# A change to a kernel

A Trainium2 kernel in raw Bass. Each change is traced through the code before it is run; then its result is given, and at the end why.

## The inputs

From the reference program:

~~~python
D_MODEL = 1024
BATCH = 1
SEQ = 512
DEPTH = 1
HEAD_DIM = 64
HEADS_PER_GROUP = 4
DILATED_GROUPS = ((128, 1), (512, 4), (2048, 16))
N_GROUPS = len(DILATED_GROUPS)
N_ATTN_HEADS = N_GROUPS * HEADS_PER_GROUP
ATTN_WIDTH = N_ATTN_HEADS * HEAD_DIM
ATTN_OUT_WIDTH = HEADS_PER_GROUP * HEAD_DIM
ROT_DIM = HEAD_DIM // 4
ROPE_THETA = 500000.0
BLOCK = 128
POOL_WINDOWS = (2, 4, 8, 16)
POOL_GROUP_WIDTH = 128
POOL_WIDTH = len(POOL_WINDOWS) * POOL_GROUP_WIDTH
N_BRANCHES = 2
IN_WIDTH = 3 * ATTN_WIDTH + POOL_WIDTH + N_BRANCHES * D_MODEL
D_FF = 2816
RMS_EPS = 1e-6
DEPTH_2 = 2
CHUNK = 64
N_MIXERS = 2
N_HEADS = 16
HEAD_DIM_2 = D_MODEL // N_HEADS
IDX_HEADS = 8
IDX_DIM = 64
TOPK_MAX = 256
Q_BLOCK = 128
ROPE_THETA_2 = 10000.0
SSM_GROUP = 16
N_GROUPS_2 = D_MODEL // SSM_GROUP
SSM_STATE = 64
CONV_W = 3
EPS = 1e-6
NEG = -1e30
N_ATTN = (DEPTH_2 + 1) // 2
N_SSM = DEPTH_2 // 2
IN_COLS = 3 * D_MODEL + IDX_HEADS * IDX_DIM + IDX_DIM + IDX_HEADS
def setup_inputs(seed=0):
    out = dict(first_inputs(seed))
    for name, value in second_inputs(seed + 1).items():
        if name != "x":
            out[name + "_2"] = value
    return out
def setup_inputs(seed=0):
    import zlib
    import numpy as np
    out = dict(_drawn_inputs(seed))
    spreads = {}
    factors = {'ffn1_norm': 5.332,
     'mix_norm': 5.013,
     'pool_scale': 5.573,
     'ffn2_norm': 6.749,
     'norm_mix_2': 8.0,
     'norm_ffn_2': 6.393,
     'attn_q_gain_2': 8.0,
     'attn_k_gain_2': 8.0,
     'ssm_a_re_2': 64.0,
     'ssm_a_im_2': 35.64,
     'ssm_log_dt_2': 43.32,
     'ssm_b_re_2': 46.888,
     'ssm_b_im_2': 48.896,
     'ssm_c_re_2': 46.64,
     'ssm_c_im_2': 51.92,
     'ffn_conv_b_2': 6.872}
    for name, (base, spread) in spreads.items():
        noise = np.random.default_rng([zlib.crc32(name.encode()), seed]).standard_normal(out[name].shape)
        drawn = base * np.exp(spread * noise) if base else spread * noise
        out[name] = __import__('jax').numpy.asarray(drawn.astype(out[name].dtype))
    for name, factor in factors.items():
        out[name] = (out[name] * factor).astype(out[name].dtype)
    return out
~~~

## The kernel

This version passes the check below. Parts that the changes do not touch are left out, as marked.

~~~python
from contextlib import ExitStack
import numpy as np
import concourse.bass as bass
from concourse import mybir
F32 = mybir.dt.float32
I32 = mybir.dt.int32
ALU = mybir.AluOpType
ACT = mybir.ActivationFunctionType
AX = mybir.AxisListType
P = 128
T = 512
D = 1024
KC = D // P
F = 2816
FC = F // P
NB = T // P
EPS = 1e-6
RING = 4
# ... lines 19 to 23 left out
HALF = T // 2
# ... lines 25 to 33 left out
TOPK = min(256, T // 4)
ROUNDS = TOPK // 8
# ... lines 36 to 41 left out
CONST = {}
def shape_constants():
# ... lines 44 to 61 left out
    cos, sin = np.ones((P, T)), np.zeros((P, T))
# ... lines 63 to 71 left out
    first = band & (kj >= P)
# ... lines 73 to 101 left out
VROWS = {}
VTILES = 6
def vector_rows():
    at = 0
# ... lines 106 to 116 left out
def vector_columns(inputs):
    rows = np.zeros((VTILES * P, P), np.float32)
    def put(at, x):
        x = np.asarray(x).reshape(-1, P)
        rows[at:at + x.shape[0]] = x
# ... lines 122 to 127 left out
    for name in ("attn_q_gain_2", "attn_k_gain_2"):
        gain = np.asarray(inputs[name]).reshape(2, HD // 2)
        put(VROWS[name], np.tile(gain, (2, 1)))
        put(VROWS[name + " swapped"], np.tile(gain[::-1], (2, 1)))
# ... lines 132 to 152 left out
def ffn_events(k):
# ... lines 154 to 156 left out
    for q in range(KC // 2):
        events += [("down", q, name) for name in ("P1", "P6", "P7", "P5", "slot0", "slot1", "P2", "P4", "P3")]
# ... lines 159 to 168 left out
COPIES0 = running([FC + (KC // 2 if k in STRASSEN_DOWN else 0) for k in range(4)])
IN_COPIES0 = running([len(x) * (NP - 1) for x in INNER])
QUADS0 = running([Q_UP[k] + (KC // 2 * Q_DOWN if k in STRASSEN_DOWN else 0) for k in range(4)])
# ... lines 172 to 178 stand in the diff
          ("ffn3", FFN_SLOTS[3], FFN_TILES[3])]
SLOT0, TILE0 = {}, {}
_n = _e = 0
# ... lines 182 to 188 left out
def slot_frees():
    frees = {}
    def put(n, e):
        frees[n] = e
# ... lines 193 to 210 left out
    for s in range(6 + 8):
        put(n + s, e + 7 * s + 7)
    n, e = n + 14, e + 7 * 14
    for s in range(2):
        put(n + s, e + 2 * s + 2)
    n, e = n + 2, e + 4
    for s in range(3):
        put(n + s, e + 16)
    n, e = n + 3, e + 16
    for s in range(4):
        put(n + s, e + 7 * s + 7)
    n, e = SLOT0["mix2"], TILE0["mix2"]
    put(n, e + 2)
    put(n + 1, e + 4)
    put(n + 2, e + 5)
    n, e = n + 3, e + 6
# ... lines 227 to 235 stand in the diff
        put(n + s, e + 7 * s + 7)
    n, e = SLOT0["ssm"], TILE0["ssm"]
    for w in range(2):
        put(n + w, e + GLU["plain", 1, w])
    for b in range(1, 4):
        for w in range(2):
            put(n + 2 * b + w, e + GLU[b, w, "P3"])
# ... lines 243 to 253 left out
def build(nc, a, out, stop=None):
    ctx = ExitStack()
    with ctx:
        def sb(name, shape, dt=F32):
            return ctx.enter_context(nc.sbuf_tensor(name, shape, dt))
        def sem(name):
            return ctx.enter_context(nc.semaphore(name))
        xT = sb("xT", [P, KC, T])
        hT = sb("hT", [P, KC, T])
# ... lines 263 to 269 left out
        sq = sb("sq", [P, 2, T])
# ... lines 271 to 273 left out
        act_t = sb("act_t", [P, 4, T])
        phase = sb("phase", [P, 24576])
        extra = sb("extra", [P, 3 * P])
        ps = ctx.enter_context(nc.psum_tensor("ps", [P, 8, T], F32))
        def C(name, rows=P):
            lo, hi = CONST[name]
            return const[0:rows, lo:hi]
# ... lines 281 to 299 left out
        u2 = sb("u2", [P, 2, HALF])
# ... lines 301 to 361 left out
        w_loaded = [sem(f"w_loaded{i}") for i in range(RING)]
        tile_done = sem("tile_done")
# ... lines 364 to 380 left out
        cond_done = sem("cond_done")
        ada_step = sem("ada_step")
        mod_done = sem("mod_done")
# ... lines 384 to 395 stand in the diff
        o_copied = sem("first_output_products_copied")
        o_quad = sem("output_quadrant_steps")
        s_scores = sem("scores1")
        s_soft = sem("soft1")
        s_sum = sem("sum1")
# ... lines 401 to 430 left out
        def slot_wait(pe, n):
            pe.wait_ge(w_loaded[n % RING], 16 * (n // RING + 1))
        def load_slot(sp, n, src, dst_cols=None):
            if n >= RING:
                sp.wait_ge(tile_done, FREES[n - RING])
            _, c, w = src.shape
            dst = ring[:, n % RING, 0:c * w].rearrange("p (c w) -> p c w", c=c)
            sp.dma_start(dst, src).then_inc(w_loaded[n % RING], 16)
# ... lines 439 to 461 left out
        def wtile(n, c, chunks, lo, hi):
            width = {KC: WCOL, FC // 2: WCOL}[chunks]
            return ring[:, n % RING, c * width + lo:c * width + hi]
        def h_before(norm):
            return KC * (norm - (norm > 3))
        def down_pe(pe, k, after_half=None):
# ... lines 468 to 470 left out
            for q in range(4):
                for s in range(2):
                    slot_wait(pe, nd + 2 * q + s)
# ... lines 474 to 490 left out
        def up_blocks(n):
            x = ring[:, n % RING, 0:SLOT_W].rearrange("p (j c x) -> p j c x", j=2, c=KC // 2)
            return x[:, 0, :, 0:P], x[:, 1, :, 0:P], x[:, 0, :, P:], x[:, 1, :, P:]
# ... lines 494 to 496 left out
        def mixes(n, chunks):
            x = ring[:, n % RING, SLOT_W:].rearrange("p (s c x) -> p s c x", s=3, c=KC // 2)
            return x[:, 0, 0:chunks], x[:, 1, 0:chunks], x[:, 2, 0:chunks]
        def left_of(blocks, sums):
            a11, a12, a21, a22 = blocks
            s1, s2, s4 = sums
            return {"P1": a11, "P2": a12, "P3": s4, "P4": a22, "P5": s1, "P6": s2, "P7": a21}
        COMBINED_AT = {"P5": 1, "P6": 2, "P7": 3, "P3": 4}
        def combine(pool, i, blocks, sums):
            a11, a12, a21, a22 = blocks
            s1, s2, s4 = sums
            pool.tensor_tensor(s1, a21, a22, ALU.add).then_inc(combined, 1)
            pool.wait_ge(combined, i + 1)
            pool.tensor_tensor(s2, s1, a11, ALU.subtract).then_inc(combined, 1)
            pool.tensor_tensor(a21, a11, a21, ALU.subtract).then_inc(combined, 1)
            pool.wait_ge(combined, i + 2)
            pool.tensor_tensor(s4, a12, s2, ALU.subtract).then_inc(combined, 1)
# ... lines 514 to 519 left out
        def combine_pool(pool, k):
            n0, e0 = SLOT0[f"ffn{k}"], TILE0[f"ffn{k}"]
            for p in range(NP):
                for w in range(2):
                    n = n0 + 2 * p + w
                    pool.wait_ge(w_loaded[n % RING], 16 * (n // RING + 1))
# ... lines 526 to 540 left out
        T1_AT, T2_AT, T3_AT, T4_AT = 1, 2, 3, 4
        MIXED_OF = {"P5": T1_AT, "P6": T2_AT, "P7": T3_AT, "P4": T4_AT}
        def h_mix_dve(dve, k):
            i, h0 = 4 * k, h_before(NORM_OF_FFN[k])
            lo, hi = slice(0, KC // 2), slice(KC // 2, KC)
            b11, b12, b21, b22 = (hT[:, c, t * HALF:(t + 1) * HALF] for c in (lo, hi) for t in range(2))
            t1, t2, t4 = (hx[:, s] for s in range(3))
# ... lines 548 to 568 left out
        def h_inner_mix(dve, k, w, name):
            b11, b12, b21, b22 = inner_right(w)
            t1, t2, t4 = inner_sums(k, w)[0]
# ... lines 572 to 587 left out
        def h_inner_last_pool(pool, k):
            b11, b12, b21, b22 = inner_right(4)
            t1, t2, t4 = inner_sums(k, 4)[0]
# ... lines 591 to 598 left out
        def strassen_up_pe(pe, k):
            n0, e0 = SLOT0[f"ffn{k}"], TILE0[f"ffn{k}"]
            norm, h0 = NORM_OF_FFN[k], h_before(NORM_OF_FFN[k])
            right = {"P1": lambda c: hT[:, c, 0:HALF], "P2": lambda c: hT[:, KC // 2 + c, 0:HALF],
# ... lines 603 to 605 left out
            def inner(p, w, name):
                b11, b12, b21, b22 = inner_right(w)
                t1, t2, t4 = inner_sums(k, w)[0]
                tokens = {"P1": b11, "P2": b21, "P3": b22, "P4": t4, "P5": t1, "P6": t2, "P7": b12}[name]
                left = left_of(inner_left(k, p, w), inner_sums(k, w)[1])[name]
# ... lines 611 to 639 left out
            for p in range(NP):
                bank_of["P4"] = 0 if p else 2
                for w, name in pair_steps(k, p):
# ... lines 643 to 666 left out
                    left = left_of(up_blocks(n), mixes(n, KC // 2))[name]
# ... lines 668 to 674 left out
        def strassen_down_pe(pe, k, between=None):
            n0 = SLOT0[f"ffn{k}"] + FC
            x0 = KC * NORM_OF_FFN[k]
            def right(name, r):
                b11, b12, b21, b22 = (gT[:, (4 * r + j) * HALF:(4 * r + j + 1) * HALF] for j in range(4))
                return {"P1": b11, "P2": b21, "P3": b22, "P4": gx(r, 2), "P5": gx(r, 0), "P6": gx(r, 1), "P7": b12}[name]
            for q in range(KC // 2):
                bank_of = {name: 4 * (q % 2) + b for name, b in
                           (("P1", 0), ("P2", 0), ("P6", 1), ("P7", 2), ("P4", 2), ("P5", 3), ("P3", 3))}
                for half, names in enumerate((("P1", "P6", "P7", "P5"), ("P2", "P4", "P3"))):
                    for g, (lo, hi) in enumerate(GROUPS):
# ... lines 686 to 688 left out
                        for name in names:
# ... lines 690 to 715 left out
                            left = left_of(down_blocks(n, hi - lo), mixes(n, hi - lo))[name]
# ... lines 717 to 852 left out
        def strassen_silu_act(act, k, after=lambda p: None):
# ... lines 854 to 897 left out
        def strassen_silu_dve(dve, k, after=lambda p: None):
# ... lines 899 to 936 left out
        def strassen_down_act(act, k, after=lambda q: None):
# ... lines 938 to 946 left out
        def strassen_residual_dve(dve, k, factor, add=None):
# ... lines 948 to 1024 left out
        def residual_dve(dve, n, tile, bank_of, factor, after=None, squares=True):
# ... lines 1026 to 1040 left out
        def sum_columns(pe, src, at, first, last, step=1, moving=None):
# ... lines 1042 to 1166 left out
        def shift_act(act, n, first, shift, after=None):
# ... lines 1168 to 1209 left out
        def out_combine_pool(pool, at, n, q, steps=range(4)):
# ... lines 1211 to 1226 left out
        def out_mix_dve(dve, at, c, b11, b12, b21, b22, t1, t2, t4, steps=range(4)):
# ... lines 1228 to 1317 left out
        def swap_halves_act(act, dst, src, signal):
            for part in range(4):
                to, of = part * 32, (part ^ 1) * 32
                act.activation(dst[to:to + 32], src[of:of + 32], ACT.Copy).then_inc(signal, 1)
# ... lines 1322 to 1324 left out
        PRODUCTS = ("P1", "P6", "P7", "P5", "P2", "P4", "P3")
# ... lines 1326 to 1383 left out
            def gemm(out, n, t, src, chunks=KC, first=None):
                for c in range(chunks):
                    if first is not None:
                        first(c)
                    mm = pe.matmul(out, wtile(n, c, KC, t * P, (t + 1) * P), src(c),
                                   start=(c == 0), stop=(c == chunks - 1))
                mm.then_inc(tile_done, 1)
# ... lines 1391 to 1575 left out
        def mix1_act(act):
# ... lines 1577 to 1584 left out
            def first(s, bank):
# ... lines 1586 to 1648 left out
        def mix1_dve(dve):
            lo, hi = slice(0, KC // 2), slice(KC // 2, KC)
            b11, b12, b21, b22 = (hT[:, c, t * HALF:(t + 1) * HALF] for c in (lo, hi) for t in range(2))
            t1, t2, t3, t4 = (token_mix[:, n] for n in range(4))
# ... lines 1653 to 1659 left out
            def quad_step(s, step, banks, c12, c21, c22):
                u = u2[:, s % 2, :]
                dve.wait_ge(tile_done, e1 + E_SLOTS + 7 * s + (2, 3, 4, 6, 7)[step - 1])
                if step == 1:
                    dve.wait_ge(m_copied, s + 1)
                    ins = dve.tensor_tensor(u, u, ps[:, banks[1], 0:HALF], ALU.add)
                elif step == 2:
                    dve.wait_ge(m_quad, 5 * s + 1)
                    ins = dve.tensor_tensor(c22, u, ps[:, banks[2], 0:HALF], ALU.add)
                elif step == 3:
                    dve.wait_ge(m_quad, 5 * s + 2)
                    ins = dve.tensor_tensor(c22, c22, ps[:, banks[3], 0:HALF], ALU.add)
                elif step == 4:
                    ins = dve.tensor_tensor(c21, u, ps[:, banks[2], 0:HALF], ALU.add)
                else:
                    ins = dve.tensor_tensor(c12, u, ps[:, banks[3], 0:HALF], ALU.add)
# ... lines 1676 to 1683 left out
                dve.tensor_tensor(out, of(x), of(C("cos")), ALU.mult).then_inc(roped, 1)
                dve.wait_ge(swapped, 4 * (t + 1))
                dve.tensor_tensor(turned, turned, C("sin"), ALU.mult).then_inc(roped, 1)
                dve.wait_ge(roped, 3 * t + 2)
                dve.tensor_tensor(out, out, of(turned), ALU.add).then_inc(roped, 1)
            for s in range(6):
                base = 4 if s % 2 == 0 else 0
                banks = (base, base + 1, base + 2, base + 3)
                c12, c21, c22 = (projected[s % 2][:, j * HALF:(j + 1) * HALF] for j in (1, 2, 3))
# ... lines 1693 to 1788 left out
            for m in range(KC):
# ... lines 1790 to 1792 left out
                dve.tensor_tensor(act_t[:, m % 2, :], ps[:, m % 2, :], gates[KC + m], ALU.mult).then_inc(s_merge, 1)
# ... lines 1794 to 1810 left out
        def mix1_pool(pool):
            for s in range(6 + 8):
                n = n1 + 3 + s
                a11, a12, a21, a22 = up_blocks(n)
                s1w, s2w, s4w = mixes(n, KC // 2)
                pool.wait_ge(w_loaded[n % RING], 16 * (n // RING + 1))
                pool.tensor_tensor(s1w, a21, a22, ALU.add).then_inc(m_combined, 1)
                pool.wait_ge(m_combined, 4 * s + 1)
                pool.tensor_tensor(s2w, s1w, a11, ALU.subtract).then_inc(m_combined, 1)
                pool.tensor_tensor(a21, a11, a21, ALU.subtract).then_inc(m_combined, 1)
                pool.wait_ge(m_combined, 4 * s + 2)
                pool.tensor_tensor(s4w, a12, s2w, ALU.subtract).then_inc(m_combined, 1)
# ... lines 1823 to 1886 left out
        def tables_act(act):
            act.wait_ge(s_ang, 8)
            act.activation(C("sin"), C("cos"), ACT.Sin, scale=C("half_sign")).then_inc(s_sin, 1)
            act.activation(C("cos"), C("cos"), ACT.Abs).then_inc(s_sin, 1)
            act.wait_ge(s_sin, 2)
            act.activation(C("cos"), C("cos"), ACT.Sin, bias=C("half_pi"), scale=-1.0).then_inc(s_sin, 1)
        r2 = Region()
        qk2 = r2.take(16 * T).rearrange("p (j t) -> p j t", j=16)
        v2 = r2.take(NB * D).rearrange("p (i d) -> p i d", i=NB)
        r_index = r2.at
        index_qk = r2.take(5 * T)
        iqk = index_qk.rearrange("p (j t) -> p j t", j=5)
        score = r2.take(SALL)
        work = r2.take(SALL)
# ... lines 1901 to 1906 stand in the diff
        nm2 = r2.take(6)
        sum2 = r2.take(6)
        r_gained = r2.at
        gained = [r2.take(T) for _ in range(4)]
        out_mix2 = phase[:, r_gained:r_gained + 3 * (KC // 2) * HALF].rearrange("p (s c t) -> p s c t", s=3, c=KC // 2)
        assert r_gained + 3 * (KC // 2) * HALF <= 24576
        def heads_right(name, c):
            return {"P1": qk2[:, c, 0:HALF], "P2": qk2[:, KC // 2 + c, 0:HALF],
# ... lines 1915 to 1922 stand in the diff
        assert V_DONE[-1] == 12
        FILLERS = [*range(1, 9), *range(10, 18), *range(19, 27)]
        rbuf = (acc, rs)
        weight_rows = sq[0:IDX, 0, :]
        evac2 = sem("proj2_evacuated")
# ... lines 1928 to 1930 left out
        s_hlog = sem("head_logarithms")
        roped2 = sem("index_roped")
        s_logit = sem("index_logits")
# ... lines 1934 to 1938 left out
        s_ss = sem("head_squares")
        s_hroot = sem("head_inverse_roots")
        s_hn = sem("head_norms")
        s_hswap = sem("head_halves_swapped")
        s_hrope = sem("head_roped")
# ... lines 1944 to 1953 left out
        def mix2_loads(sp):
            w = feat(a["attn_w_in_2"][0])
            for s in range(2):
                load_slot(sp, n2 + s, w[:, :, 3 * D + s * WCOL:3 * D + (s + 1) * WCOL])
            load_slot(sp, n2 + 2, w[:, :, 3 * D + IDX * HD:3 * D + IDX * HD + HD + IDX])
            for s in (8, 9, 10, *range(8), 11):
                load_slot(sp, n2 + (3 + s - 8 if 8 <= s < 11 else 6 + s if s < 8 else 14), w[:, :, s * WCOL:(s + 1) * WCOL])
            wo = feat(a["attn_w_out_2"][0])
            for s in range(4):
# ... lines 1963 to 1968 stand in the diff
            hn = h_before(4)
            def gemm(out, n, t, src, first=None):
                for c in range(KC):
                    if first is not None:
                        first(c)
                    mm = pe.matmul(out, wtile(n, c, KC, t * P, (t + 1) * P), src(c),
                                   start=(c == 0), stop=(c == KC - 1))
                mm.then_inc(tile_done, 1)
            for t in range(4):
                if t % 2 == 0:
                    slot_wait(pe, n2 + t // 2)
                gemm(ps[:, t, :], n2 + t // 2, t % 2, lambda c: hT[:, c, :],
                     first=(lambda c: pe.wait_ge(h_ready, hn + c + 1)) if t == 0 else None)
            slot_wait(pe, n2 + 2)
            pe.wait_ge(swapped2, 4 * 2)
            wk = ring[:, (n2 + 2) % RING, 0:KC * (HD + IDX)].rearrange("p (c w) -> p c w", c=KC)
# ... lines 1985 to 1993 left out
            def v_half(half):
                k, part = half // 2, half % 2
                s, i = k // 4, k % 4
                if part == 0:
                    if i == 0:
                        slot_wait(pe, n2 + 3 + s)
                    if k < 3:
                        pe.wait_ge(swapped2, 4 * (3 + k))
                    else:
                        pe.wait_ge(evac2, C2_V if k == 3 else C2_V + k - 3)
# ... lines 2004 to 2015 left out
            for y, (i, x) in enumerate(LOGITS):
                if y >= 4:
                    pe.wait_ge(s_relu, y - 3)
                rows_of = slice((x % 2) * HD, (x % 2 + 1) * HD)
                pe.matmul(ps[:, 4 + y % 4, 0:(i + 1) * P], iqk[rows_of, x // 2, i * P:(i + 1) * P],
                          iqk[rows_of, 4, 0:(i + 1) * P], start=True, stop=True).then_inc(s_logit, 1)
                for _ in range(V_HALVES[y]):
                    v_half(half)
# ... lines 2024 to 2056 stand in the diff
                n = FILLERS.index(st)
                i, c = 1 + n // KC, n % KC
                if c == 0:
                    pe.wait_ge(evac2, C2_V3 + i)
                mm = pe.matmul(ps[:, 7, 0:256], hT[:, c, i * P:(i + 1) * P], wtile(n2 + 14, c, KC, 0, 256),
                               start=(c == 0), stop=(c == KC - 1))
# ... lines 2063 to 2068 stand in the diff
                    if i == 0:
                        pe.wait_ge(s_hn, 9 + pair)
                    if u >= 2:
                        pe.wait_ge(s_mask2, 3 * (u - 2) + 2)
# ... lines 2073 to 2077 left out
                filler(st)
                if 2 <= st < NU2 + 2:
                    u, (pair, i) = st - 2, UNITS2[st - 2]
# ... lines 2081 to 2089 left out
                if st >= 3:
# ... lines 2091 to 2095 left out
                    if pair == 6:
                        pe.wait_ge(evac2, C2_V3 + 4)
# ... lines 2098 to 2104 left out
            outputs_pe(pe, 1, n2 + 15, 4 * KC, heads_right, lambda c: pe.wait_ge(s_o2, c + 1))
        def mix2_act(act):
            for t in range(4):
                act.wait_ge(tile_done, e2 + t + 1)
                if t >= 2:
                    act.wait_ge(roped2, 3 * (t - 2) + 3)
                act.activation(act_t[:, t % 2, :], ps[:, t % 4, :], ACT.Copy).then_inc(evac2, 1)
                swap_halves_act(act, act_t[:, 2 + t % 2, :], ps[:, t % 4, :], swapped2)
            act.wait_ge(tile_done, e2 + 5)
            act.activation(weight_rows, ps[HD:HD + IDX, 0, :], ACT.Copy, scale=IDX ** -0.5).then_inc(s_wrows, 1)
            act.wait_ge(roped2, 9)
            for half in range(2):
                act.activation(act_t[half * HD:(half + 1) * HD, 0, :], ps[0:HD, 0, :], ACT.Copy).then_inc(evac2, 1)
            for part in range(4):
                to, of = part * 32, (1 - part % 2) * 32
                act.activation(act_t[to:to + 32, 2, :], ps[of:of + 32, 0, :], ACT.Copy).then_inc(swapped2, 1)
            act.wait_ge(tile_done, e2 + E2_W + 1)
            act.activation(wi, ps[:, 1, 0:NB * IDX], ACT.Copy).then_inc(evac2, 1)
            for n, name in enumerate(("attn_q_gain_2", "attn_k_gain_2")):
                act.activation(gained[2 * n], C("cos"), ACT.Copy, scale=vec(name, 0)).then_inc(s_gained, 1)
                act.activation(gained[2 * n + 1], C("sin"), ACT.Copy, scale=vec(name + " swapped", 0)).then_inc(s_gained, 1)
            def v_copy(k):
                act.wait_ge(tile_done, e2 + E2_V + k + 1)
                act.activation(v2[:, k % 4, k // 4 * 256:(k // 4 + 1) * 256], ps[:, (k + 2) % 4, 0:256], ACT.Copy)\
                    .then_inc(evac2, 1)
# ... lines 2130 to 2132 left out
            for y, (i, x) in enumerate(LOGITS):
                w = (i + 1) * P
                act.wait_ge(s_logit, y + 1)
                if y >= 4:
                    act.wait_ge(s_idx, y - 3)
                act.activation(act_t[:, y % 4, 0:w], ps[:, 4 + y % 4, 0:w], ACT.Relu, scale=HD ** -0.5)\
                    .then_inc(s_relu, 1)
                for k in range(V_DONE[y - 1] if y else 2, V_DONE[y]):
                    v_copy(k)
            act.wait_ge(s_idx, len(LOGITS))
            def logarithm(v):
# ... lines 2144 to 2174 stand in the diff
                    u, (pair, i) = st - 2, UNITS2[st - 2]
                    w = (i + 1) * P
                    act.wait_ge(s_t2, u + 1)
                    if u >= 2:
                        act.wait_ge(s_pv2, u - 1)
                    act.activation(pt2[u % 2][:, 0, 0:w], ps[:, 4, 0:w], ACT.Copy).then_inc(s_tca, 1)
                if st < NU2:
                    u, (pair, i) = st, UNITS2[st]
# ... lines 2183 to 2185 left out
                    for s in range(2):
                        x, o = soft2[u % 3][:, s, 0:(i + 1) * P], 2 * (u % 3) + s
                        act.activation(x, x, ACT.Exp, bias=nm2[:, o:o + 1], scale=HD ** -0.5,
                                       accum_out=sum2[:, o:o + 1]).then_inc(s_exp2, 1)
                if st >= 3 and UNITS2[st - 3][1] == NB - 1:
                    pair = UNITS2[st - 3][0]
                    act.wait_ge(s_pv2, st - 2)
                    act.activation(qk2[:, pair, :], ps[:, 6, :], ACT.Copy).then_inc(s_o2, 1)
                if st in FILLERS[KC - 1::KC]:
                    last_v_copy(1 + FILLERS.index(st) // KC)
        def mix2_dve(dve):
            dve.wait_ge(s_sin, 3)
            for t in range(5):
                dve.wait_ge(evac2, t + 1 if t < 4 else 6)
                dve.tensor_tensor(iqk[:, t, :], act_t[:, t % 2, :], C("cos"), ALU.mult).then_inc(roped2, 1)
                dve.wait_ge(swapped2, 4 * (t + 1))
                dve.tensor_tensor(act_t[:, 2 + t % 2, :], act_t[:, 2 + t % 2, :], C("sin"), ALU.mult).then_inc(roped2, 1)
                dve.wait_ge(roped2, 3 * t + 2)
                dve.tensor_tensor(iqk[:, t, :], iqk[:, t, :], act_t[:, 2 + t % 2, :], ALU.add).then_inc(roped2, 1)
# ... lines 2205 to 2207 left out
            def top_round(i, n):
                values = row(work if n else score, i)
                if n:
                    dve.wait_ge(s_top, top_of[i])
                dve.max(top8[:, i, :], values).then_inc(s_top, 1)
                dve.wait_ge(s_top, top[0] + 1)
                dve.match_replace(row(work, i), top8[:, i, :], values, GONE).then_inc(s_top, 1)
                top[0] += 2
                top_of[i] = top[0]
            def choose(i):
                dve.wait_ge(s_top, top_of[i])
                dve.tensor_scalar(row(bias2, i), row(work, i), GONE, BIG, ALU.not_equal, ALU.mult).then_inc(s_bias, 1)
            dve.tensor_copy(bias2[:, 0:P], C("admissible")).then_inc(s_adm, 1)
            dve.wait_ge(evac2, C2_V)
            for y, (i, x) in enumerate(LOGITS):
                dst = row(score, i)
                dve.wait_ge(s_relu, y + 1)
                relu, w = act_t[:, y % 4, 0:(i + 1) * P], wi[:, i * IDX + x:i * IDX + x + 1]
# ... lines 2226 to 2236 left out
                if i < 3:
                    top_round(3, x if i == 2 else IDX + x)
            choose(3)
            dve.wait_ge(s_adm, NB)
# ... lines 2241 to 2266 stand in the diff
                dve.wait_ge(s_o2, d + 1)
# ... lines 2268 to 2273 stand in the diff
                    u = st - 1
                    o = 2 * (u % 3)
                    dve.wait_ge(s_exp2, 2 * (u + 1))
                    dve.reciprocal(sum2[:, o:o + 2], sum2[:, o:o + 2]).then_inc(s_inv2, 1)
                if st < NU2:
                    u, (pair, i) = st, UNITS2[st]
# ... lines 2280 to 2290 left out
                if st >= 2:
                    u, (pair, i) = st - 2, UNITS2[st - 2]
# ... lines 2293 to 2295 left out
                        dve.wait_ge(s_pv2, u - 1)
                    dve.tensor_copy(pt2[u % 2][:, 1, 0:w], ps[:, 5, 0:w]).then_inc(s_tcd, 1)
            mix_heads(2, (2, 3))
# ... lines 2299 to 2304 stand in the diff
                    x, o = soft2[u % 3][:, s, 0:(i + 1) * P], 2 * (u % 3) + s
                    pool.tensor_scalar(x, x, sum2[:, o:o + 1], 0.0, ALU.mult, ALU.add).then_inc(s_norm2, 1)
            for q in range(KC // 2):
                out_combine_pool(pool, 1, n2 + 15 + q, q)
# ... lines 2309 to 2316 left out
        def strassen_conv_act(act, k):
            e0, p0, l = TILE0[f"ffn{k}"], FC * k, k - 2
            def first(p, w):
# ... lines 2320 to 2322 left out
                act.activation(u2[:, w, :], ps[:, 4 * w, 0:HALF], ACT.Copy).then_inc(u_copied, 1)
            def last(p, w):
                act.wait_ge(tile_done, e0 + EVENTS[k]["up", p, w, "P2"])
                if p >= 1:
                    act.wait_ge(taps, TAPS * l + 8 * (p - 1) + 2 * tap_place(p - 1, w, 0) + 2)
                act.activation(quadrants[w][:, 0:HALF], ps[:, 4 * w, 0:HALF], ACT.Copy).then_inc(last_copied, 1)
            def base(p, w, i):
# ... lines 2330 to 2334 left out
                act.activation(conv_tile(p, w, i), quadrants[w][:, i * T:(i + 1) * T], ACT.Identity,
                               bias=conv_bias(l, w, 2 * p + i), scale=conv_weight(l, 2, w, 2 * p + i))\
# ... lines 2337 to 2943 left out
                act.wait_ge(tile_done, e3 + GLU[b, w, "P1"])
# ... lines 2945 to 2949 left out
                act.wait_ge(tile_done, e3 + GLU[b, 0, "P2"])
# ... lines 2951 to 3020 left out
                dve.wait_ge(tile_done, e3 + GLU[b, w, ("P6", "P7", "P5", "P4", "P3")[step - 1]])
# ... lines 3022 to 3054 left out
                dve.wait_ge(tile_done, e3 + GLU[b, 1, "P2"])
# ... lines 3056 to 3340 left out
~~~

## The check

Each version is built for the chip and then run in the instruction-level simulator with its race detector on. The run must end, and the outputs must be finite and agree with the reference within bounds. A version can fail by a data race, a semaphore race, a deadlock, NaN or inf, wrong values, a read of memory that it has not written, or a refusal by the build. The simulator fills memory that was never written with NaN and refuses most reads of bytes that still belong to an earlier tile. The race detector takes semaphore waits and drains, with what follows from them, as order. Queue order serves between TensorE's matmuls and transposes, except in the row-tile case below; on another engine it does not order a compute instruction's write after an earlier compute instruction's read, whatever the distance. It also counts as data races, when nothing orders them, two engines on one PSUM bank and 32-partition quadrant, reads included; two matmuls from different row tiles of one tiling mode into one bank and quadrant; and two Pool instructions in which different Q7 cores both read or both write the same 16 partitions, the cores being counted from each operand's start partition. A wait on an engine's compute instruction covers its earlier compute instructions. Most reads of SBUF or PSUM bytes last written under another tensor's name are refused, padding included.

## Change 1, to the kernel above

~~~diff
--- before.py
+++ after.py
@@ -172,7 +172,9 @@
 COMBINED0 = running([COMBINED_UP[k] + (12 * (KC // 2) if k in STRASSEN_DOWN else 0) for k in range(4)])
 G_MIXED0 = running([4 * NP if k in STRASSEN_DOWN else 0 for k in range(4)])
 M1_SLOTS, M1_TILES = 3 + 6 + 8 + 2 + 3 + 4, 12 + 7 * 6 + 7 * 8 + 4 + 16 + 7 * 4
-M2_SLOTS, M2_TILES = 2 + 1 + 3 + 8 + 1 + 4, 4 + 1 + 1 + 12 + 16 + 4 + 7 * 4
+HEAD_PLAIN, HEAD_SLOTS = 2, 8
+HEAD_TILES = 2 * HEAD_PLAIN + 7 * (HEAD_SLOTS - HEAD_PLAIN)
+M2_SLOTS, M2_TILES = 2 + 1 + 3 + HEAD_SLOTS + 1 + 4, 4 + 1 + 1 + 12 + HEAD_TILES + 4 + 7 * 4
 SSM_SLOTS, SSM_TILES = 8, 4 + 3 * 2 * 7
 _order = [("ffn0", FFN_SLOTS[0], FFN_TILES[0]), ("mix1", M1_SLOTS, M1_TILES), ("ffn1", FFN_SLOTS[1], FFN_TILES[1]),
           ("mix2", M2_SLOTS, M2_TILES), ("ffn2", FFN_SLOTS[2], FFN_TILES[2]), ("ssm", SSM_SLOTS, SSM_TILES),
@@ -227,9 +229,9 @@
     for s in range(3):
         put(n + s, e + 4 * s + 4)
     n, e = n + 3, e + 12
-    for s in range(8):
-        put(n + s, e + 2 * s + 2)
-    n, e = n + 8, e + 16
+    for s in range(HEAD_SLOTS):
+        put(n + s, e + 2 * s + 2 if s < HEAD_PLAIN else e + 2 * HEAD_PLAIN + 7 * (s - HEAD_PLAIN) + 7)
+    n, e = n + HEAD_SLOTS, e + HEAD_TILES
     put(n, e + 4)
     n, e = n + 1, e + 4
     for s in range(4):
@@ -384,12 +386,12 @@
         evac1 = sem("proj1_evacuated")
         swapped = sem("halves_swapped")
         roped = sem("roped")
-        m_mixed = sem("tokens1_combined")
+        m_mixed = sem("mixer_tokens_combined")
         v_chunks = sem("values1_chunks")
-        m_combined = sem("weights1_combined")
-        m_copied = sem("first_products1_copied")
-        m_quad = sem("quadrant1_steps")
-        m_last = sem("first_quadrants1_copied")
+        m_combined = sem("mixer_weights_combined")
+        m_copied = sem("mixer_first_products_copied")
+        m_quad = sem("mixer_quadrant_steps")
+        m_last = sem("mixer_first_quadrants_copied")
         m_gexp = sem("gate1_exponentials")
         o_mixed = sem("mixer_outputs_combined")
         o_combined = sem("output_weights_combined")
@@ -1901,6 +1903,9 @@
         bias2 = r2.take(SALL)
         soft2 = [phase[:, r_index:][:, j * 2 * T:(j + 1) * 2 * T].rearrange("p (s k) -> p s k", s=2) for j in range(3)]
         pt2 = [r2.take(2 * T).rearrange("p (s k) -> p s k", s=2) for _ in range(2)]
+        head_parts = [x.rearrange("p s k -> p (s k)") for x in pt2]
+        head_mix = [iqk[:, 2 * n:2 * n + 2, :].rearrange("p j (h t) -> p (j h) t", h=2) for n in range(2)] \
+            + [qk2[:, 14:16, :].rearrange("p j (h t) -> p (j h) t", h=2), v2[:, :, 3 * HALF:]]
         wi = r2.take(NB * IDX)
         top8 = r2.take(NB * 8).rearrange("p (i k) -> p i k", i=NB)
         mx2 = r2.take(6)
@@ -1915,8 +1920,13 @@
                     "P3": qk2[:, KC // 2 + c, HALF:], "P4": out_mix2[:, 2, c], "P5": out_mix2[:, 0, c],
                     "P6": out_mix2[:, 1, c], "P7": qk2[:, c, HALF:]}[name]
         e2, n2 = TILE0["mix2"], SLOT0["mix2"]
-        E2_W, E2_V, E2_QK, E2_V3, E2_OUT = 5, 6, 18, 34, 38
-        C2_V, C2_QK, C2_V3 = 7, 19, 51
+        E2_W, E2_V, E2_QK = 5, 6, 18
+        E2_PARTS = E2_QK + 2 * HEAD_PLAIN
+        E2_V3 = E2_QK + HEAD_TILES
+        E2_OUT = E2_V3 + 4
+        C2_V, C2_QK, C2_SQ = 7, 19, 19 + 4 * HEAD_PLAIN
+        C2_V3 = C2_SQ + 2 * (HEAD_SLOTS - HEAD_PLAIN)
+        T_MIXED0, T_COMBINED0, T_COPIED0, T_QUAD0, T_LAST0 = 4, 4 * 14, 14, 5 * 14, 6
         LOGITS = [(i, x) for i in (3, 2, 1) for x in range(IDX)]
         V_HALVES = [0, 1] * 4 + [0, 2] * 8
         V_DONE = [(4 + sum(V_HALVES[:y + 1])) // 2 for y in range(len(LOGITS))]
@@ -1963,6 +1973,10 @@
                 load_slot(sp, n2 + 15 + s, wo[:, :, s * WCOL:(s + 1) * WCOL])
         UNITS2 = [(pair, i) for pair in range(H2 // 2) for i in range(NB)]
         NU2 = len(UNITS2)
+        def head_bank(s, k):
+            return (4 * s - 4 + k) % 6
+        def head_step(s, step):
+            return 5 * (s - HEAD_PLAIN) + step
         def head2(base, h):
             return qk2[(h % 2) * HD:(h % 2 + 1) * HD, base + h // 2, :]
         def mix2_pe(pe):
@@ -2024,33 +2038,82 @@
                     half += 1
             pe.wait_ge(s_relu, len(LOGITS))
             def last_values(i):
-                if i == 0:
-                    slot_wait(pe, n2 + 14)
-                pe.wait_ge(evac2, C2_QK + 2 * (12 + i) + 2)
-                pe.wait_ge(s_hswap, 4 * (13 + i))
+                slot_wait(pe, n2 + 14)
+                pe.wait_ge(m_quad, T_QUAD0 + head_step(HEAD_SLOTS - 2, 5))
                 for c in range(KC):
-                    mm = pe.matmul(ps[:, i, 0:256], hT[:, c, i * P:(i + 1) * P], wtile(n2 + 14, c, KC, 0, 256),
+                    mm = pe.matmul(ps[:, 4, 0:256], hT[:, c, i * P:(i + 1) * P], wtile(n2 + 14, c, KC, 0, 256),
                                    start=(c == 0), stop=(c == KC - 1))
                 mm.then_inc(tile_done, 1)
-            for t in range(17):
-                if t == 16:
-                    last_values(0)
-                if t < 16:
-                    if t % 2 == 0:
-                        slot_wait(pe, n2 + 6 + t // 2)
-                    if t >= 4:
-                        pe.wait_ge(evac2, C2_QK + 2 * (t - 4) + 2)
-                        pe.wait_ge(s_hswap, 4 * (t - 3))
+            def sum_squares(v):
+                if v < 2 * HEAD_PLAIN:
+                    pe.wait_ge(evac2, C2_QK + 2 * v + 1)
+                else:
+                    pe.wait_ge(evac2, C2_SQ + v - 2 * HEAD_PLAIN + 1)
+                if v >= 2:
+                    pe.wait_ge(s_hlog, v - 1)
+                pe.matmul(ps[:, 6 + v % 2, :], C("head_ones"), sq[:, v % 2, :], start=True, stop=True)\
+                    .then_inc(s_ss, 1)
+            right = {"P1": lambda c: hT[:, c, 0:HALF], "P2": lambda c: hT[:, KC // 2 + c, 0:HALF],
+                     "P3": lambda c: hT[:, KC // 2 + c, HALF:], "P4": lambda c: head_mix[3][:, c, :],
+                     "P5": lambda c: head_mix[0][:, c, :], "P6": lambda c: head_mix[1][:, c, :],
+                     "P7": lambda c: head_mix[2][:, c, :]}
+            def head_bank_free(s, name):
+                if s == 2:
+                    if name in ("P7", "P5"):
+                        t = ("P7", "P5").index(name)
+                        pe.wait_ge(evac2, C2_QK + 2 * t + 2)
+                        pe.wait_ge(s_hswap, 4 * (t + 1))
+                    return
+                if name in ("P1", "P6"):
+                    j = ("P1", "P6").index(name)
+                    if s == 3:
+                        pe.wait_ge(evac2, C2_QK + 2 * (2 + j) + 2)
+                        pe.wait_ge(s_hswap, 4 * (3 + j))
                     else:
-                        pe.wait_ge(evac2, C2_V + (11 if t == 0 else 12))
-                    gemm(ps[:, t % 4, :], n2 + 6 + t // 2, t % 2, lambda c: hT[:, c, :])
-                if 1 <= t <= 16:
-                    v = t - 1
-                    pe.wait_ge(evac2, C2_QK + 2 * v + 1)
-                    if v >= 2:
-                        pe.wait_ge(s_hlog, v - 1)
-                    pe.matmul(ps[:, 4 + v % 2, :], C("head_ones"), sq[:, v % 2, :], start=True, stop=True)\
-                        .then_inc(s_ss, 1)
+                        pe.wait_ge(m_quad, T_QUAD0 + head_step(s - 2, 4 + j))
+                elif name == "P7":
+                    pe.wait_ge(m_last, T_LAST0 + s - HEAD_PLAIN)
+                elif name == "P5":
+                    pe.wait_ge(m_quad, T_QUAD0 + head_step(s - 1, 1))
+            def head_part(s, name):
+                n = n2 + 6 + s
+                if name == "P1":
+                    slot_wait(pe, n)
+                if name == "P2":
+                    pe.wait_ge(m_copied, T_COPIED0 + s - HEAD_PLAIN + 1)
+                if name == "P4":
+                    pe.wait_ge(m_quad, T_QUAD0 + head_step(s, 2))
+                if name == "P3":
+                    pe.wait_ge(m_quad, T_QUAD0 + head_step(s, 3))
+                if name in COMBINED_AT:
+                    pe.wait_ge(m_combined, T_COMBINED0 + 4 * (s - HEAD_PLAIN) + COMBINED_AT[name])
+                if s == HEAD_PLAIN and name in MIXED_OF:
+                    pe.wait_ge(m_mixed, T_MIXED0 + MIXED_OF[name])
+                left = left_of(up_blocks(n), mixes(n, KC // 2))[name]
+                bank = head_bank(s, {"P1": 0, "P2": 0, "P6": 1, "P7": 2, "P4": 2, "P5": 3, "P3": 3}[name])
+                for c in range(KC // 2):
+                    mm = pe.matmul(ps[:, bank, 0:HALF], left[:, c], right[name](c),
+                                   start=(name in ("P1", "P6", "P7", "P5") and c == 0), stop=(c == KC // 2 - 1),
+                                   skip_group_check=True)
+                mm.then_inc(tile_done, 1)
+            for t in range(2 * HEAD_PLAIN):
+                if t % 2 == 0:
+                    slot_wait(pe, n2 + 6 + t // 2)
+                pe.wait_ge(evac2, C2_V + (11 if t == 0 else 12))
+                gemm(ps[:, t % 4, :], n2 + 6 + t // 2, t % 2, lambda c: hT[:, c, :])
+                if t >= 1:
+                    sum_squares(t - 1)
+            for s in range(HEAD_PLAIN, HEAD_SLOTS):
+                for name in PRODUCTS:
+                    head_bank_free(s, name)
+                    head_part(s, name)
+                    if name == "P6":
+                        if s > HEAD_PLAIN:
+                            sum_squares(2 * s - 2)
+                        sum_squares(2 * s - 1)
+            last_values(0)
+            sum_squares(2 * HEAD_SLOTS - 2)
+            sum_squares(2 * HEAD_SLOTS - 1)
             def filler(st):
                 if st not in FILLERS:
                     return
@@ -2063,6 +2126,8 @@
                 if c == KC - 1:
                     mm.then_inc(tile_done, 1)
             pe.wait_ge(evac2, C2_V3 + 1)
+            pe.wait_ge(m_quad, T_QUAD0 + head_step(HEAD_SLOTS - 1, 5))
+            pe.wait_ge(m_last, T_LAST0 + HEAD_SLOTS - HEAD_PLAIN)
             for st in range(NU2 + 3):
                 if st < NU2:
                     u, (pair, i) = st, UNITS2[st]
@@ -2144,31 +2209,61 @@
                 act.wait_ge(s_ss, v + 1)
                 if v >= 2:
                     act.wait_ge(s_hn, v - 1)
-                act.activation(rbuf[v % 2][:, :], ps[:, 4 + v % 2, :], ACT.Ln, bias=C("eps"),
+                act.activation(rbuf[v % 2][:, :], ps[:, 6 + v % 2, :], ACT.Ln, bias=C("eps"),
                                scale=1.0 / HD).then_inc(s_hlog, 1)
             def inverse_root(v):
                 act.wait_ge(s_hlog, v + 1)
                 act.activation(rbuf[v % 2][:, :], rbuf[v % 2][:, :], ACT.Exp, scale=-0.5).then_inc(s_hroot, 1)
-            for t in range(17):
-                paired = t >= 2 and t % 2 == 0
-                if paired:
-                    logarithm(t - 2)
-                if t < 16:
-                    act.wait_ge(tile_done, e2 + E2_QK + t + 1)
-                    if t >= 2:
-                        act.wait_ge(s_ss, t - 1)
-                    act.activation(sq[:, t % 2, :], ps[:, t % 4, :], ACT.Square).then_inc(evac2, 1)
-                    act.activation(qk2[:, t, :], ps[:, t % 4, :], ACT.Copy).then_inc(evac2, 1)
-                    if t >= 4:
-                        act.wait_ge(s_hrope, 3 * (t - 4) + 3)
-                    swap_halves_act(act, act_t[:, t % 4, :], ps[:, t % 4, :], s_hswap)
-                if paired:
-                    logarithm(t - 1)
-                    inverse_root(t - 2)
-                    inverse_root(t - 1)
+            def head_half(s, j):
+                return head_parts[s % 2][:, j * T:(j + 1) * T]
+            def head_square(s, j):
+                v = 2 * s + j
+                act.wait_ge(s_ss, v - 1)
+                act.activation(sq[:, v % 2, :], head_half(s, j), ACT.Square).then_inc(evac2, 1)
+            def head_swap(s, j):
+                v = 2 * s + j
+                act.wait_ge(s_hrope, 3 * (v - 4) + 3)
+                swap_halves_act(act, act_t[:, v % 4, :], head_half(s, j), s_hswap)
+            for t in range(2 * HEAD_PLAIN):
+                if t == 2:
+                    logarithm(0)
+                act.wait_ge(tile_done, e2 + E2_QK + t + 1)
+                if t >= 2:
+                    act.wait_ge(s_ss, t - 1)
+                act.activation(sq[:, t % 2, :], ps[:, t % 4, :], ACT.Square).then_inc(evac2, 1)
+                act.activation(qk2[:, t, :], ps[:, t % 4, :], ACT.Copy).then_inc(evac2, 1)
+                swap_halves_act(act, act_t[:, t % 4, :], ps[:, t % 4, :], s_hswap)
+                if t == 2:
+                    logarithm(1)
+                    inverse_root(0)
+                    inverse_root(1)
+            for s in range(HEAD_PLAIN, HEAD_SLOTS + 1):
+                if s > HEAD_PLAIN:
+                    act.wait_ge(m_quad, T_QUAD0 + head_step(s - 1, 5))
+                    act.wait_ge(m_last, T_LAST0 + s - HEAD_PLAIN)
+                    head_square(s - 1, 0)
+                    head_square(s - 1, 1)
+                if s < HEAD_SLOTS:
+                    act.wait_ge(tile_done, e2 + E2_PARTS + 7 * (s - HEAD_PLAIN) + 1)
+                    if s >= HEAD_PLAIN + 2:
+                        act.wait_ge(m_quad, T_QUAD0 + head_step(s - 2, 5))
+                    act.activation(u2[:, s % 2, :], ps[:, head_bank(s, 0), 0:HALF], ACT.Copy).then_inc(m_copied, 1)
+                if s > HEAD_PLAIN:
+                    head_swap(s - 1, 0)
+                    head_swap(s - 1, 1)
+                logarithm(2 * s - 2)
+                logarithm(2 * s - 1)
+                if s < HEAD_SLOTS:
+                    act.wait_ge(tile_done, e2 + E2_PARTS + 7 * (s - HEAD_PLAIN) + 5)
+                    if s >= HEAD_PLAIN + 2:
+                        act.wait_ge(s_hrope, 3 * (2 * s - 3) + 3)
+                    act.activation(head_parts[s % 2][:, 0:HALF], ps[:, head_bank(s, 0), 0:HALF], ACT.Copy)\
+                        .then_inc(m_last, 1)
+                inverse_root(2 * s - 2)
+                inverse_root(2 * s - 1)
             def last_v_copy(i):
                 act.wait_ge(tile_done, e2 + E2_V3 + i + 1)
-                act.activation(v2[:, i, 3 * 256:], ps[:, 7 if i else 0, 0:256], ACT.Copy).then_inc(evac2, 1)
+                act.activation(v2[:, i, 3 * 256:], ps[:, 7 if i else 4, 0:256], ACT.Copy).then_inc(evac2, 1)
             last_v_copy(0)
             for st in range(NU2 + 3):
                 if 2 <= st < NU2 + 2:
@@ -2241,26 +2336,74 @@
             for n in range(ROUNDS):
                 top_round(2, n)
             choose(2)
-            for n in range(ROUNDS):
-                top_round(1, n)
-            choose(1)
+            def last_rounds(first, count):
+                for n in range(first, min(first + count, ROUNDS)):
+                    top_round(1, n)
+                    if n == ROUNDS - 1:
+                        choose(1)
             def head_norm(v):
                 dve.wait_ge(s_hroot, v + 1)
                 dve.wait_ge(s_hrope, 3 * v + 3)
                 dve.tensor_tensor(qk2[:, v, :], qk2[:, v, :], rbuf[v % 2][:, :], ALU.mult).then_inc(s_hn, 1)
             dve.wait_ge(s_gained, 4)
-            for t in range(17):
-                if t < 16:
-                    cos, sin = gained[0:2] if t < KC else gained[2:4]
+            def head_rope(t):
+                cos, sin = gained[0:2] if t < KC else gained[2:4]
+                if t < 2 * HEAD_PLAIN:
+                    x = qk2[:, t, :]
                     dve.wait_ge(evac2, C2_QK + 2 * t + 2)
-                    dve.tensor_tensor(qk2[:, t, :], qk2[:, t, :], cos, ALU.mult).then_inc(s_hrope, 1)
-                    dve.wait_ge(s_hswap, 4 * (t + 1))
-                    dve.tensor_tensor(act_t[:, t % 4, :], act_t[:, t % 4, :], sin, ALU.mult).then_inc(s_hrope, 1)
-                    dve.wait_ge(s_hrope, 3 * t + 2)
-                    dve.tensor_tensor(qk2[:, t, :], qk2[:, t, :], act_t[:, t % 4, :], ALU.add).then_inc(s_hrope, 1)
-                if t >= 2 and t % 2 == 0:
-                    head_norm(t - 2)
-                    head_norm(t - 1)
+                else:
+                    x = head_parts[t // 2 % 2][:, t % 2 * T:(t % 2 + 1) * T]
+                    dve.wait_ge(m_quad, T_QUAD0 + head_step(t // 2, 5))
+                    dve.wait_ge(m_last, T_LAST0 + t // 2 - HEAD_PLAIN + 1)
+                dve.tensor_tensor(qk2[:, t, :], x, cos, ALU.mult).then_inc(s_hrope, 1)
+                dve.wait_ge(s_hswap, 4 * (t + 1))
+                dve.tensor_tensor(act_t[:, t % 4, :], act_t[:, t % 4, :], sin, ALU.mult).then_inc(s_hrope, 1)
+                dve.wait_ge(s_hrope, 3 * t + 2)
+                dve.tensor_tensor(qk2[:, t, :], qk2[:, t, :], act_t[:, t % 4, :], ALU.add).then_inc(s_hrope, 1)
+            def head_quad(s, step):
+                u, bank = u2[:, s % 2, :], lambda k: ps[:, head_bank(s, k), 0:HALF]
+                c12, c21, c22 = (head_parts[s % 2][:, j * HALF:(j + 1) * HALF] for j in (1, 2, 3))
+                dve.wait_ge(tile_done, e2 + E2_PARTS + 7 * (s - HEAD_PLAIN) + (2, 3, 4, 6, 7)[step - 1])
+                if step == 1:
+                    dve.wait_ge(m_copied, T_COPIED0 + s - HEAD_PLAIN + 1)
+                    ins = dve.tensor_tensor(u, u, bank(1), ALU.add)
+                elif step == 2:
+                    dve.wait_ge(m_quad, T_QUAD0 + head_step(s, 1))
+                    ins = dve.tensor_tensor(c22, u, bank(2), ALU.add)
+                elif step == 3:
+                    dve.wait_ge(m_quad, T_QUAD0 + head_step(s, 2))
+                    ins = dve.tensor_tensor(c22, c22, bank(3), ALU.add)
+                elif step == 4:
+                    ins = dve.tensor_tensor(c21, u, bank(2), ALU.add)
+                else:
+                    ins = dve.tensor_tensor(c12, u, bank(3), ALU.add)
+                ins.then_inc(m_quad, 1)
+            head_rope(0)
+            head_rope(1)
+            last_rounds(0, 5)
+            head_rope(2)
+            head_norm(0)
+            head_norm(1)
+            head_rope(3)
+            for s in range(HEAD_PLAIN, HEAD_SLOTS):
+                at = 5 + 4 * (s - HEAD_PLAIN)
+                head_quad(s, 1)
+                last_rounds(at, 1)
+                if s > HEAD_PLAIN:
+                    head_rope(2 * s - 2)
+                head_quad(s, 2)
+                last_rounds(at + 1, 1)
+                head_quad(s, 3)
+                last_rounds(at + 2, 1)
+                if s > HEAD_PLAIN:
+                    head_rope(2 * s - 1)
+                head_quad(s, 4)
+                last_rounds(at + 3, 1)
+                head_quad(s, 5)
+                head_norm(2 * s - 2)
+                head_norm(2 * s - 1)
+            head_rope(2 * HEAD_SLOTS - 2)
+            head_rope(2 * HEAD_SLOTS - 1)
             dve.wait_ge(s_bias, 3)
             def mix_heads(c, steps):
                 d = KC // 2 + c
@@ -2268,6 +2411,9 @@
                 out_mix_dve(dve, 1, c, qk2[:, c, 0:HALF], qk2[:, c, HALF:], qk2[:, d, 0:HALF], qk2[:, d, HALF:],
                             out_mix2[:, 0, c], out_mix2[:, 1, c], out_mix2[:, 2, c], steps)
             for st in range(NU2 + 2):
+                if st == 1:
+                    head_norm(2 * HEAD_SLOTS - 2)
+                    head_norm(2 * HEAD_SLOTS - 1)
                 if st >= 24:
                     mix_heads((st - 24) // 4, ((st - 24) % 4,))
                 if 1 <= st <= NU2:
@@ -2299,6 +2445,27 @@
             mix_heads(3, range(4))
             outputs_dve(dve, 1, 5, e2 + E2_OUT, lambda m: shift_of(0, 2, m))
         def mix2_pool(pool):
+            lo, hi = slice(0, KC // 2), slice(KC // 2, KC)
+            b11, b12, b21, b22 = (hT[:, c, t * HALF:(t + 1) * HALF] for c in (lo, hi) for t in range(2))
+            t1, t2, t3, t4 = head_mix
+            pool.wait_ge(s_logit, len(LOGITS))
+            pool.tensor_tensor(t1, b12, b11, ALU.subtract).then_inc(m_mixed, 1)
+            pool.wait_ge(m_mixed, T_MIXED0 + T1_AT)
+            pool.tensor_tensor(t2, b22, t1, ALU.subtract).then_inc(m_mixed, 1)
+            pool.tensor_tensor(t3, b22, b12, ALU.subtract).then_inc(m_mixed, 1)
+            pool.wait_ge(m_mixed, T_MIXED0 + T2_AT)
+            pool.tensor_tensor(t4, b21, t2, ALU.subtract).then_inc(m_mixed, 1)
+            for s in range(HEAD_PLAIN, HEAD_SLOTS):
+                n, i = n2 + 6 + s, 4 * (s - HEAD_PLAIN)
+                a11, a12, a21, a22 = up_blocks(n)
+                sum1, sum_all, sum4 = mixes(n, KC // 2)
+                pool.wait_ge(w_loaded[n % RING], 16 * (n // RING + 1))
+                pool.tensor_tensor(sum1, a21, a22, ALU.add).then_inc(m_combined, 1)
+                pool.wait_ge(m_combined, T_COMBINED0 + i + 1)
+                pool.tensor_tensor(sum_all, sum1, a11, ALU.subtract).then_inc(m_combined, 1)
+                pool.tensor_tensor(a21, a11, a21, ALU.subtract).then_inc(m_combined, 1)
+                pool.wait_ge(m_combined, T_COMBINED0 + i + 2)
+                pool.tensor_tensor(sum4, a12, sum_all, ALU.subtract).then_inc(m_combined, 1)
             for u, (pair, i) in enumerate(UNITS2):
                 pool.wait_ge(s_inv2, u + 1)
                 for s in range(2):
~~~

### Trace

1. Hunks in order.
- 172: `HEAD_PLAIN, HEAD_SLOTS = 2, 8`; `HEAD_TILES` = 4 + 42 = 46; the mix2 tile total grows.
- 227: tile counts that free the ring slots of the q/k weights.
- 384: semaphores renamed and shared by both mixers.
- 1901: `head_parts` over `pt2`; `head_mix` over `iqk`, `qk2[:, 14:16]` and the last quarter of `v2`.
- 1915: event constants and the bases `T_*0`.
- 1963: `head_bank`, `head_step`.
- 2024 and 2063: PE issues 4 plain tiles, then 6 seven-product slots on banks 0-5; head squares move to banks 6 and 7; last values go to bank 4.
- 2144: ACT copies, squares, swaps, logarithms.
- 2241 and 2268: DVE quadrant steps interleaved with top-k rounds, rope and norms; norms 14 and 15 move to st == 1.
- 2299: Pool token and weight combinations.

2. Algebra. Pool forms t1=b12-b11, t2=b22-t1, t3=b22-b12, t4=b21-t2. Weights are s1=a21+a22, s2=s1-a11, a21:=a11-a21, s4=a12-s2. Bank 0 holds P1, then P1+P2 = c11. Step 1 gives u=P1+P6. Steps 2 and 3 give c22=u+P7+P5. P4 adds onto P7, so step 4 gives c21=u+P7+P4. P3 adds onto P5, so step 5 gives c12=u+P5+P3. These are the Winograd identities. `right` pairs P5, P6, P7, P4 with t1, t2, t3, t4, as `MIXED_OF` does.

3. Accumulation bits. Only P1, P6, P7 and P5 have `start` at c == 0, one per bank. P2, P4 and P3 write the same 256 columns without it. The Trainium skill's PSUM page says such a matmul adds where the bit is set, and the first product set it. The reads between are synchronised, which that page allows.

4. Shapes. `iqk[:, 0:2, :]` with (j h) merged has strides 512 and 256, which gives 4 x 256. `v2[:, :, 3 * HALF:]` is 4 x 256. `head_parts` is 1024 wide: c11, c12, c21, c22 at 0, 256, 512, 768, so `head_half(s, 0)` is output rows 0-127 over all tokens. Pool touches SBUF only.

5. Tile counts. Plain tiles give 4; each slot gives P1..P3 as 1..7 in `PRODUCTS` order P1, P6, P7, P5, P2, P4, P3. DVE waits (2,3,4,6,7) and ACT waits 1 and 5, which match. Frees: s=0 at e+2, s=2 at e+11, s=7 at e+46. `E2_V3` = 64. `C2_SQ` = 27, plus 12 squares makes `C2_V3` = 39; `last_v_copy(0)` makes 40, which PE awaits as `C2_V3 + 1`.

6. Shared semaphores. Do the bases equal the first mixer's totals? Pool's loop `range(6 + 8)` increments `m_combined` four times per slot: 56. `quad_step` waits `m_copied` s+1 and uses 5 steps per slot, consistent with 14 and 70. That `m_last` reaches 6 and `m_mixed` 4 lies in lines left out; the six first-projection slots and four `token_mix` tiles agree. Pool's mix2 increments of `m_mixed` come after `s_logit` 24, long after PE consumed the first four. `m_copied` and `m_last` can stay ACT's, `m_quad` DVE's.

7. PSUM banks. s=2: 4,5,0,1; s=3: 2,3,4,5; s=4: 0,1,2,3; s=5 repeats s=2; s=7: 0..3. At s=2, banks 4 and 5 are free after `s_relu` 24; 0 and 1 wait for the copy and swap of tiles 0 and 1. At s=3, banks 2 and 3 wait for tiles 2 and 3; bank 4 waits `m_last` of s=2; bank 5 waits step 1 of s=2. At s=4, bank 0 held P7/P4 of s=2, awaited at step 4; bank 1 step 5; bank 2 `m_last` of s=3; bank 3 step 1 of s=3. The pattern repeats through s=7. Within a slot P2 waits `m_copied`, P4 step 2, P3 step 3, so every read precedes the next write to that bank.

8. Bank 4 for last values: s=6 used it as k=2, and `head_step(6, 5)` covers that. Could a filler hit bank 7 while ACT reads square sum 15? PE waits evac2 40, signalled by `last_v_copy(0)`, which ACT issues after `logarithm(15)`. The same wait covers bank 6 and the copy out of bank 4.

9. Buffers overwritten. `iqk` is rewritten after `pool.wait_ge(s_logit, len(LOGITS))`. `head_mix[2]` is overwritten by `head_rope(14)`, after step 5 of s=7, whose tile wait covers P7. `v2`'s quarter is overwritten after `E2_V3 + 1`, behind all P4. `soft2[0]` covers `head_mix[0]`; DVE passed step 5 of s=7 first. `soft2[2]` covers scores; `dve.wait_ge(s_bias, 3)` closes the top-k reads.

10. `head_parts[s % 2]` reuse. DVE writes c22 of s=4 over s=2. In iteration 3 `head_rope(4)` and `head_rope(5)` waited `s_hswap` 20 and 24, covering ACT's swaps and earlier squares; their own reads are covered by `s_hrope` 3t+2. ACT writes c11 of s=4 after `s_hrope` 18, which is rope 5. Both close. `u2` of s is rewritten only after step 5 of s-2, and `act_t` after rope v-4.

11. `sq`, `rbuf`: square v waits `s_ss` v-1, so the sum of v-2 has read its buffer. Logarithm v waits `s_hn` v-1, so norm v-2 has read `rbuf`. Sum v waits `s_hlog` v-1 for its bank. All indices match.

12. Pool ring work. The in-place a21 write comes after the wait on sum1, so the earlier read is ordered. P3 awaits all four combinations, so the free count also covers Pool's writes. The mix columns of slot n are written after its load, which waited for slot n-4.

13. Deadlock, s=2. PE P1 and P6, then sum 3, which needs square 3 and logarithm 1: both precede on ACT. ACT copies P1, then logarithms 2 and 3 need norms 0 and 1, which DVE issues before its slot loop. Those need roots 0 and 1, issued at t == 2. Then P2, `m_last`, roots 2 and 3; DVE's norms 2 and 3 follow step 5. No cycle.

14. Middle trip, s=4. ACT needs step 5 of s=3, then squares 6 and 7 need sums 4 and 5 from PE's s=3. P1 is copied, and swaps 6 and 7 need ropes 2 and 3. PE's sums 6 and 7 need logarithms 4 and 5. ACT logarithms 6 and 7 need norms 4 and 5, at DVE's end of s=3. DVE rope 6 needs swap 6, which ACT reaches without step 2 of s=4. Progress holds.

15. Last trip. ACT at s=8 squares 14 and 15 after sums 12 and 13; PE's last values need slot n2+14, loaded once s=4 is done. Sums 14 and 15 need logarithms 12 and 13. DVE ropes 14 and 15 need swaps only. Norms 14 and 15 at st == 1 need roots before `last_v_copy(0)`; PE's scores at st 0 await `s_hn` 9, so they do not depend on these norms; pair 6 awaits `s_hn` 15.

16. Top-k: `ROUNDS` = 16. Rounds 0-4 first, 5-8 at s=2, 9-12 at s=3, 13-15 at s=4, with `choose(1)` at 15; later calls have empty ranges. Bias is complete before the units.

17. Weighing. No fault was found in printed lines; the residue is the hidden `m_last` and `m_quad` totals of the first mixer. The riskiest new access is the filler's bank 7 beside ACT's logarithm, closed by `pe.wait_ge(evac2, C2_V3 + 1)`. Strassen in fp32 adds only small error before the norm. The forecast is a pass.

Verdict before the run: it passes the check (chance of passing: 85 in 100).

### Result

The version passed the check. It also gave the right result on a Trainium2 chip.

## Why change 1 passed

A near version failed with a data race:

~~~text
RaceCondition: Single-core race (core 0)
READ(phase) without proper synchronization with prior op WRITE(phase) which is Activation instruction #579, but this READ is only synchronized with Activation instructions through #578.
Prior Instruction I-11541 : ACT Activation wait:S[tile_done]>=865 out=[dt.float32@phase_set+18688:[[24576, 128], [1, 256]]] in=[dt.float32@ps_set+2048:[[4096, 128], [1, 256]], 0, 1, 0] func=ActivationFunctionType.Copy  update:S[mixer_first_quadrants_copied]++1
[cut]
~~~

From that version to this one:

~~~diff
--- before.py
+++ after.py
@@ -2241,4 +2241,5 @@
                 if s > HEAD_PLAIN:
                     act.wait_ge(m_quad, T_QUAD0 + head_step(s - 1, 5))
+                    act.wait_ge(m_last, T_LAST0 + s - HEAD_PLAIN)
                     head_square(s - 1, 0)
                     head_square(s - 1, 1)
~~~

The easiest break is ACT reading back its own write. In `mix2_act`, ACT copies c11 into `head_parts[s % 2][:, 0:HALF]` and increments `m_last`. One trip later `head_square(s - 1, 0)` reads that region.

`act.wait_ge(m_quad, T_QUAD0 + head_step(s - 1, 5))` orders DVE's three quadrants, but DVE's steps never wait on that copy. `act.wait_ge(m_last, T_LAST0 + s - HEAD_PLAIN)` does, for squares and swaps alike.

The near version lacks exactly this line. Its message names a WRITE of 256 columns from PSUM column 2048, which is bank 4 = `head_bank(2, 0)`: the `m_last` copy at s = 2, Activation #579. The READ is likely ACT's `head_square(2, 0)`; the cut message does not print it. "Only synchronized … through #578" fits: after the copy, `inverse_root(3)` waits `s_hlog` 4, which covers `logarithm(3)`, the ACT instruction just before it.

The rule comes from the checker's text and the message: order is semaphore waits, drains and what follows from them, so queue order on ACT does not serve. The Trainium skill's VectorE page measures stale same-engine reads, a ScalarE accumulator output among them; the near version on the chip is not run.

The trace in hindsight. The forecast was right. Step 15's "need swaps only" leaves out waits: `head_rope` also waits `m_quad` and `m_last`, which ACT itself awaits before those swaps. Steps 7, 10 and 11 decided most of it: bank rotation, reuse of `head_parts`, and the `sq` and `rbuf` indices all recount as stated.

The trace missed the real risk. Step 14 passes from "ACT needs step 5 of s=3" to squares 6 and 7 without the `m_last` wait, and step 10 treats only overwriting, not ACT reading c11 after its own write.

Step 6 rests on left-out lines for the first mixer's `m_last` 6 and `m_mixed` 4; the passing run supports the bases. It also settles the progress argued in steps 13 to 15.

To carry over. When a matrix product is assembled in SBUF by two engines, check that the reader's waits or drains, with what follows from them, cover every writer, its own engine's earlier copy included: the other engine's last step covers only that engine's own earlier compute and what it had itself waited for.
